# A change to a kernel

A Trainium2 kernel in Tile. Each change is traced through the code before it is run; then its result is given, and at the end why.

## The inputs

From the reference program:

~~~python
D_MODEL = 1024
BATCH = 1
SEQ = 512
DEPTH = 2
HEAD_DIM = 64
A_WIDTH = D_MODEL // 2
A_HEADS = A_WIDTH // HEAD_DIM
CHUNK = 128
B_WIDTH = D_MODEL // 2
CONV_WIDTH = 31
IN_WIDTH = 2 * A_WIDTH + 2 * B_WIDTH
ATTN_HEADS = D_MODEL // HEAD_DIM
DILATED_PATTERNS = ((128, 1), (512, 4), (2048, 16))
BLOCK = 128
ROPE_THETA = 10000.0
D_FF = 2816
FFN_CONV_WIDTH = 3
EPS = 1e-6
NEG = -1e30
NSA_Q_HEADS = 6
NSA_KV_HEADS = 2
NSA_HPG = NSA_Q_HEADS // NSA_KV_HEADS
NSA_WIDTH = NSA_Q_HEADS * HEAD_DIM
N_BRANCH = 3
NSA_KV_COLS = N_BRANCH * 2 * NSA_KV_HEADS * HEAD_DIM
CMP_BLOCK = 32
CMP_STRIDE = 16
CMP_HIDDEN = 64
SEL_BLOCK = 64
SEL_TOP_N = 16
WINDOW = 512
FORCE_SCORE = 1.0e4
GLA_HEADS = 6
GLA_DK = 32
GLA_DV = 64
GLA_WIDTH = GLA_HEADS * GLA_DV
GLA_GATE_RANK = 16
GLA_GATE_NORM = 16.0
GLA_CHUNK = 64
POOL_WINDOWS = (2, 4, 8, 16)
POOL_GROUPS = 4
POOL_GROUP = 64
POOL_WIDTH = POOL_GROUPS * POOL_GROUP
MIX_WIDTH = NSA_WIDTH + GLA_WIDTH + POOL_WIDTH
D_FF_2 = 4 * D_MODEL
def setup_inputs(seed=0):
    out = dict(first_inputs(seed))
    for name, value in second_inputs(seed + 1).items():
        if name != "x":
            out[name + "_2"] = value
    return out
def setup_inputs(seed=0):
    import zlib
    import numpy as np
    out = dict(_drawn_inputs(seed))
    spreads = {}
    factors = {'even_norm_g': 2.928,
     'even_b_in': 2.966,
     'even_v_ln_g': 8.0,
     'even_v_ln_b': 8.0,
     'even_b_s': 5.792,
     'even_conv_ln_g': 4.707,
     'even_conv_ln_b': 5.315,
     'odd_norm_g': 8.0,
     'ffn_norm_g': 2.909,
     'ffn_conv_b': 2.888,
     'cmp_pos_2': 22.687,
     'gla_b_gate_2': 8.0,
     'gla_norm_g_2': 23.32,
     'pool_scale_2': 22.406,
     'cmp_w1_2': 2.687}
    for name, (base, spread) in spreads.items():
        noise = np.random.default_rng([zlib.crc32(name.encode()), seed]).standard_normal(out[name].shape)
        drawn = base * np.exp(spread * noise) if base else spread * noise
        out[name] = jnp.asarray(drawn.astype(out[name].dtype))
    for name, factor in factors.items():
        out[name] = (out[name] * factor).astype(out[name].dtype)
    return out
~~~

## The kernel

This version passes the check below. Parts that the changes do not touch are left out, as marked.

~~~python
from collections import deque
from contextlib import ExitStack
import numpy as np
import concourse.bass as bass
import concourse.tile as tile
from concourse import mybir
from concourse._compat import with_exitstack
F32 = mybir.dt.float32
F32R = mybir.dt.float32r
AF = mybir.ActivationFunctionType
OP = mybir.AluOpType
S = 512
# ... lines 13 to 38 left out
    at = {}
# ... lines 40 to 62 left out
T_CMPK, T_CMPV, T_SLCK, T_WINK, T_Q, T_GQA, T_GKA, T_GB, T_PU, T_OG = 0, 1, 2, 3, 4, 7, 8, 9, 10, 12
# ... lines 64 to 80 left out
def _weights(inp):
    segs = []
    def add(name, w, pieces, per=8, order=None):
# ... lines 84 to 89 left out
        add(name, w, [piece(m, k) for m, k in mk], 8, order)
# ... lines 91 to 114 left out
    for l in range(2):
# ... lines 116 to 122 left out
        rows = sum([_r(t * 64, 64) + _r((3 + t) * 64, 64) for t in range(3)], []) + _r(384, 640)
# ... lines 124 to 134 left out
def _columns(inp):
# ... lines 136 to 160 left out
    for l in range(2):
        add(f"fw{l}", np.asarray(inp["ffn_conv_w"][l]).T.reshape(44, 128, 3).transpose(1, 0, 2).reshape(128, 132))
        add(f"fb{l}", cm(inp["ffn_conv_b"][l]))
        bg = np.asarray(inp["gla_b_gate_2"][l])
# ... lines 165 to 228 left out
def pack(inp):
# ... lines 230 to 239 left out
    rows = np.stack([inp["even_b_in"][0][512:1024], inp["even_v_ln_g"][0], inp["even_v_ln_b"][0]])
# ... lines 241 to 257 left out
        self.tiles = {}
# ... lines 259 to 294 left out
class Engine:
    def __init__(self, eng, name, clock):
        self.eng, self.name, self.clock = eng, name, clock
    def _cost(self, op, out, ins):
        n = out.free_size() if callable(out.free_size) else out.free_size
        if self.name == "PE":
# ... lines 301 to 303 left out
            rows = out.partition_size() if callable(out.partition_size) else out.partition_size
# ... lines 305 to 315 left out
    def __getattr__(self, op):
        fn = getattr(self.eng, op)
        def call(*a, **k):
            r = fn(*a, **k)
            if op == "dma_start":
                out = a[0]
                src = a[1]
# ... lines 323 to 325 left out
            aps = [x for x in a if hasattr(x, "free_size")] + [v for kk, v in k.items() if hasattr(v, "free_size") and kk != "accum_out"]
            outs = aps[:1] + ([k["accum_out"]] if k.get("accum_out") is not None else [])
# ... lines 328 to 331 left out
def tile_kernel(ctx, tc, aps, out, plan, where):
    nc = tc.nc
    clk = Clock()
    V, A, G, T = [Engine(e, n, clk) for e, n in ((nc.vector, "DVE"), (nc.scalar, "ACT"), (nc.gpsimd, "POOL"), (nc.tensor, "PE"))]
# ... lines 336 to 338 left out
    def f(ap):
        return ap.bitcast(F32)
# ... lines 341 to 350 left out
    rope_c, rope_s, mask = page("rope_c"), page("rope_s"), page("mask")
# ... lines 352 to 366 left out
    def fewer_pages(n):
        extra = lambda: [x for x in scr if not x[2]]
        no_extra.append(1)
# ... lines 370 to 400 left out
    def spawn(g):
        fast.append([g, clk.fin])
    def queue(g):
        wait.append([g, clk.fin])
    def later(fn, *deps):
# ... lines 406 to 409 left out
        fast.append([g(), max(clk.last(d) for d in deps)])
# ... lines 411 to 426 left out
    def pump():
        any_moved, moved = False, True
        while moved:
            with tc.high_priority(0):
                moved = step(fast)
            while wait and len(slow) < MAXSLOW[0]:
                slow.append(wait.popleft())
# ... lines 434 to 452 left out
    def take(n, dt=F32, base=False, spare=0):
        while not there(n + spare, base):
            yield
        return [new_page(dt, base) for _ in range(n)]
# ... lines 457 to 459 left out
    def give(*ps):
        for p in ps:
            s = slot.pop(id(p))[0]
            scr.append((*s[:3], clk.last(p)))
        order = sorted(scr, key=lambda s: s[3])
        scr.clear()
        scr.extend(order)
# ... lines 467 to 475 left out
    def bank_task(names):
        while not free_ring(names):
            yield
        return from_ring(free_ring(names))
# ... lines 480 to 482 left out
    def free_bank(b):
        rings[owner[id(b)]].append((b, clk.last(b)))
# ... lines 485 to 489 left out
    for name, width, per, n, order in plan:
        for i in order:
            uses.append((len(blocks) + i // per, i % per * width, width))
        for b in range(-(-n // per)):
            blocks.append((name, b, min(per, n - b * per) * width))
    last_use = {}
    for i, u in enumerate(uses):
        last_use[u[0]] = i
    wpos = {"dma": 0, "split": 0, "step": 0, "block": -1}
# ... lines 499 to 503 left out
    def w_split():
        i = wpos["split"]
# ... lines 506 to 511 left out
        A.copy(h, s)
        wpos["split"] += 1
        def low():
            lows.pop(i)
            V.tensor_tensor(wlo[i % NHI][:, :w], s, f(h), OP.subtract)
# ... lines 517 to 520 left out
    def w_next():
# ... lines 522 to 524 left out
        while wpos["split"] <= min(max(bi, wpos["block"]) + LS, len(blocks) - 1):
            i = wpos["split"]
# ... lines 527 to 534 left out
    def mm3(o, lh, ll, rh, rl, start, stop):
        T.matmul(o, lh, rh, start=start, stop=False, skip_group_check=True)
        T.matmul(o, lh, rl, start=False, stop=False, skip_group_check=True)
        T.matmul(o, ll, rh, start=False, stop=stop, skip_group_check=True)
    ORDERED = {"qk": "VA", "tc0": "V", "tc1": "V", "na0": "V", "na1": "V"}
    engine = dict(V=nc.vector, A=nc.scalar, G=nc.gpsimd, T=nc.tensor)
    region = []
    def part():
# ... lines 543 to 545 left out
        if n in ORDERED:
            region.append(tc.manual_schedule(engines={engine[e].engine for e in ORDERED[n]}))
# ... lines 548 to 550 left out
    HALF = (slice(0, 256), slice(256, 512))
    def dense_t(seq, xh, xl, flag, on_done, ring="D", share=False):
# ... lines 553 to 558 left out
        cnt, bank = {}, {}
        for m, k, h in seq:
# ... lines 561 to 567 left out
            cs = slice(0, 512) if h is None else HALF[h]
# ... lines 569 to 573 left out
    def dense_n(width, flag, on_done, ring="DPOS"):
        part()
        bk = [bank_now(ring) for _ in range(NT)]
        for k in range(8):
# ... lines 578 to 580 left out
            for t in range(NT):
                sl = slice(t * 128, (t + 1) * 128)
# ... lines 583 to 586 left out
    def split(h, l, src):
        A.copy(h, src)
        yield
        V.tensor_tensor(l, src, f(h), OP.subtract)
    def rms_part(tag, m, g, adder=None):
        XH[m], XL[m] = yield from take(2, F32R, True)
        A.activation(XH[m], X[m], AF.Identity, scale=g)
# ... lines 594 to 596 left out
        V.scalar_tensor_tensor(XL[m], X[m], g, f(XH[m]), OP.mult, OP.subtract)
# ... lines 598 to 601 left out
    def stats(b, c0, src, start, stop):
        for t in range(src.shape[-1] // 128):
            T.matmul(b[:, c0 + 2 * t:c0 + 2 * t + 2], src[:, t * 128:(t + 1) * 128], ones[:, :2],
                     start=start and t == 0, stop=stop,
                     skip_group_check=True)
    def spread(b, v):
        for t in range(v.shape[-1] // 2):
            T.matmul(b[:, t * 128:(t + 1) * 128], v[:, 2 * t:2 * t + 1].to_broadcast([128, 128]), ident, start=True, stop=True,
                     skip_group_check=True)
    def rms_rstd(tag, nat=False):
        yield from until(*[(tag, m) for m in range(8)])
        b = yield from bank_task("G")
        stats(b, 0, sqacc, True, True)
        yield
        A.activation(small[:, 0:8], b[:, 0:8], AF.Sqrt, scale=1.0 / D, bias=col("eps6"))
# ... lines 617 to 619 left out
        b = yield from bank_task("G")
        spread(b, small[:, 0:8])
        yield
        A.copy(rstd, b)
# ... lines 624 to 640 left out
    class Norm:
        def __init__(self, X, n, eps, key, cs, shared, rings, centred=True, inbank=False):
# ... lines 643 to 647 left out
            shared["users"].append(self)
# ... lines 649 to 652 left out
        def bank(self):
            s = self.sh
            if not s["asked"]:
                s["asked"] = True
                s["bank"] = yield from bank_task("G")
# ... lines 658 to 660 left out
        def sums(self, c, src, stop):
            stats(self.sh["bank"], self.c0 + c, src, self.sh["fresh"], stop)
            self.sh["fresh"] = False
        def first(self, m):
            self.early.append(m)
# ... lines 666 to 670 left out
            b = yield from bank_task(self.rings[0])
# ... lines 672 to 675 left out
            if not self.inbank:
# ... lines 677 to 679 left out
                A.copy(self.C, b[:, :self.w])
# ... lines 681 to 685 left out
        def less_centre(self, b, start=False):
            T.matmul(b, cmat, self.accr[:, :self.w], start=start, stop=True, skip_group_check=True)
# ... lines 688 to 746 left out
        def finish(self):
            self.moments()
            yield
            self.r = yield from bank_task(self.rings[0])
            spread(self.r, self.cols[3])
            if self.centred:
                self.nd = yield from bank_task(self.rings[1])
# ... lines 754 to 757 left out
        def moments(self):
# ... lines 759 to 761 left out
            if self.centred:
                V.tensor_scalar(dl, b[:, c0 + 8:c0 + 8 + nt], 1.0 / feats, None, OP.mult)
                V.tensor_tensor(va, dl, dl, OP.mult)
                V.scalar_tensor_tensor(va, b[:, c0 + 16:c0 + 16 + nt], 1.0 / feats, va, OP.mult, OP.subtract)
            else:
                V.tensor_scalar(va, b[:, c0 + 16:c0 + 16 + nt], 1.0 / feats, None, OP.mult)
            A.activation(rs, va, AF.Sqrt, bias=col(self.eps))
# ... lines 769 to 799 left out
    for i in range(WARM):
        T.matmul(b[:, 0:128], cmat, cmat, start=True, stop=True)
    free_bank(b)
    V.tensor_scalar(cmat, ones, -1.0 / 256, None, OP.mult)
    def even():
# ... lines 805 to 808 left out
        with tc.tile_pool(name="even", bufs=1) as ep:
# ... lines 810 to 815 left out
            with tc.issue_after(G.tensor_copy(small[:, 77:78], X[7][:, 0:1]).ins):
# ... lines 817 to 820 left out
                G.dma_start(mask, aps["tabs"][4])
                for h in range(8):
                    G.dma_start(bs[64 * (h % 2):64 * (h % 2) + 64, h // 2, :], aps["b_s"][h].partition_broadcast(64))
            C, U, VN, E = {}, {}, {}, {}
# ... lines 825 to 834 left out
            def zb_done(m, b):
                j, s = divmod(m, 2)
                def go():
# ... lines 838 to 843 left out
                    if s == 1:
                        A.activation(p, p, AF.Sigmoid, bias=col("b_in", 12 + j))
# ... lines 846 to 851 left out
            def conv(j):
# ... lines 853 to 855 left out
                for tap in range(31):
                    src, w = hp[j][:, 2 + tap:514 + tap], cst[:, w0 + tap:w0 + tap + 1]
                    if j == 0:
                        if tap == 0:
                            A.activation(c, src, AF.Identity, scale=w, bias=col("cb", j))
                        else:
                            t = ring[tap % 3]
                            A.activation(t, src, AF.Identity, scale=w)
                            G.tensor_tensor(c, c, t, OP.add)
                    elif tap == 0:
                        V.tensor_scalar(c, src, w, col("cb", j), OP.mult, OP.add)
                    else:
                        V.scalar_tensor_tensor(c, src, w, c, OP.mult, OP.add)
# ... lines 869 to 873 left out
            def conv_pe(j):
# ... lines 875 to 879 left out
                b = yield from bank_task("O")
                for n in range(7, -1, -1):
                    o = 28 - 4 * n
                    for g in range(4):
                        w = wd[2 * (j - 2) + g // 2]
                        c = 256 * (g % 2) + 32 * n
                        T.matmul(b[32 * g:32 * g + 32, o:512], w[:, c:c + 32], R[g][:, 0:512 - o], start=n == 7, stop=n == 0,
                                 skip_group_check=True, tile_position=(0, 32 * g))
# ... lines 888 to 890 left out
                A.activation(C[j], b, AF.Identity, bias=col("cb", j))
# ... lines 892 to 894 left out
            def conv_out():
                nm = Norm(C, 4, "eps6", "cln", slice(0, 512), new_shared(), "PO")
# ... lines 897 to 905 left out
                for j in range(4):
                    nm.apply(j)
                    A.activation(C[j], C[j], AF.Silu, scale=col("clg", j), bias=col("clb", j))
                    MH[4 + j], ML[4 + j] = yield from take(2, F32R)
                    yield from split(MH[4 + j], ML[4 + j], C[j])
# ... lines 911 to 913 left out
            def v_done(t, b):
                def go():
                    yield from until((tag, "rstd"))
                    p, = yield from take(1)
                    VN[t] = p
# ... lines 919 to 925 left out
                    A.activation(st[:, 0:1], st[:, 7:8], AF.Sqrt, bias=col("eps6"))
                    yield
                    V.reciprocal(st[:, 0:1], st[:, 0:1])
                    V.tensor_scalar(p, p, st[:, 6:7], st[:, 0:1], OP.subtract, OP.mult)
# ... lines 930 to 933 left out
            def u_done(j, b):
                def go():
# ... lines 936 to 938 left out
                    A.activation(p, p, AF.Gelu_apprx_tanh, bias=col("b_in", j))
                    yield
                    yield from until(*[("v", t) for t in range(NT)])
                    mb = yield from bank_task("S")
                    for c in range(NT):
                        for e in range(2):
                            h = 2 * j + e
                            T.matmul(mb[64 * e:64 * e + 64, c * 128:(c + 1) * 128], VN[c][:, h * 64:h * 64 + 64],
                                     ws[:, h * 128:(h + 1) * 128], start=True, stop=True, skip_group_check=True)
# ... lines 948 to 956 left out
                    yield from split(MH[j], ML[j], q)
# ... lines 958 to 969 left out
            drop(VN, MH, ML)
        for k in range(8):
            done.discard(("mix", k))
    def ffn(l, nxt, gname, nat):
        tag = f"f{l}"
        with tc.tile_pool(name=f"ffn{l}", bufs=1) as fp:
# ... lines 976 to 980 left out
            for gi, (a, b_) in enumerate(FG1):
                E = {}
                def up_done(m, b, a=a, E=E, gi=gi):
# ... lines 984 to 986 left out
                    def go():
# ... lines 988 to 994 left out
                        A.activation(c, u[:, 4:516], AF.Identity, scale=cst[:, w0 + 2:w0 + 3], bias=col(f"fb{l}", ch))
# ... lines 996 to 1003 left out
                        else:
# ... lines 1005 to 1008 left out
                            yield from split(MH[j], ML[j], c)
# ... lines 1010 to 1015 left out
                    drop(XH, XL)
                df = lambda k, h, gi=gi: (tag, gi, k)
                if gname is None and gi == len(FG1) - 1:
                    ev = norm_block(nxt, "fin_g", None, "eps6")
                    for seq in _seq_last(n):
                        dense_t(seq, MH, ML, df, ev)
                else:
# ... lines 1023 to 1051 stand in the diff
        T.matmul(O["bank"][e][:, c0:512], values, pt, start=O["first"][e], stop=O["left"] <= 2, skip_group_check=True)
        O["first"][e] = False
        O["left"] -= 1
    def open_out(O):
        if not O["asked"]:
            O["asked"] = True
            if O["turn"] is not None:
                yield from until(O["turn"])
            first = yield from bank_task("O")
            O["bank"] = first, (yield from bank_task("O"))
        while O["bank"] is None:
            yield
    def close_out(O, flag):
        while O["left"]:
# ... lines 1066 to 1068 left out
        for e in range(2):
            A.copy(o[ROWS[e]], O["bank"][e][ROWS[1 - e]])
        yield
        for e in range(2):
            V.tensor_tensor(o[ROWS[e]], O["bank"][e][ROWS[e]], o[ROWS[e]], OP.add)
            free_bank(O["bank"][e])
        yield
        yield from split(h, lo, o)
        give(o)
        done.add(flag)
        return h, lo
    SPARE = 4
    stat = [page(f"stat{i}", 32) for i in range(4)]
    units = [0]
    def parts(p, n):
# ... lines 1084 to 1090 stand in the diff
        P = [[pg[2 * e + 1][:, 384:512], pg[4][:, 256 * e:256 * e + 256], pg[2 * e + 1][:, 0:384], pg[2 * e]] for e in range(2)]
        st = [sv[:, 16 * e:16 * e + 16] for e in range(2)]
        rows = ROWS
# ... lines 1094 to 1113 stand in the diff
        for e in range(2):
            V.reciprocal(st[e][:, 12:16], st[e][:, 8:12])
            if gate is not None:
                V.tensor_tensor(st[e][:, 12:16], st[e][:, 12:16], gate(e), OP.mult)
            for i in (3, 2, 1, 0):
                G.tensor_scalar(P[e][i], P[e][i], st[e][:, 12 + i:13 + i], 0.0, OP.mult, OP.add)
        yield from open_out(O)
        left = [6]
        def values(grp, e, c, b):
            ph, pl = yield from take(2, F32R)
            A.copy(ph[:, :c], b[:, :c])
            yield
            V.tensor_tensor(pl[:, :c], b[:, :c], f(ph[:, :c]), OP.subtract)
            free_bank(b)
            yield
            for part in (ph, pl):
                c = 0
                for j in grp:
                    w = 512 - 128 * j
                    add_out(O, e, vsel(e, j), part[:, c:c + w], j * 128)
# ... lines 1134 to 1136 left out
        for grp in ((0,), (1, 3), (2,)):
            for e in range(2):
                while max(clk.last(pg[2 * e + 1]), clk.last(pg[2 * e])) > clk.now + LEAD:
                    yield
                b = yield from bank_task("PS")
                c = 0
                for j in grp:
                    for i in range(j, 4):
                        T.transpose(b[:, c:c + 128], P[e][i][:, j * 128:(j + 1) * 128], ident)
# ... lines 1146 to 1162 left out
    def odd(xp):
# ... lines 1164 to 1166 left out
        QK = {}
# ... lines 1168 to 1173 left out
        VN = {}
        pend = [0]
        def split_values(t, g, src, scale):
            pages = VN[t, 2 * g], VN[t, 2 * g + 1] = yield from take(2, F32R)
            views = [(src.rearrange("p (i a e c) -> p i a e c", i=2, a=2, e=2)[:, i, :, e], parts(pages[i], 2), e)
                     for i in range(2) for e in range(2)]
            for x, (hi, _), e in views:
                A.activation(hi[e], x, AF.Copy, scale=scale)
            yield
            for x, (hi, lo), e in views:
                V.scalar_tensor_tensor(lo.rearrange("p a (e c) -> p a e c", e=2)[:, :, e], x, scale, f(hi[e]),
                                       OP.mult, OP.subtract)
            done.add(("vo", t, g))
        def v_done(g):
            def ev(t, b):
                def go():
# ... lines 1190 to 1195 left out
                    raw, = yield from take(1)
                    A.activation(raw, b, AF.Copy, scale=r)
                    free_bank(b)
                    yield from until(("o", "mix", 3))
                    give(VN.pop((t, 0)), VN.pop((t, 1)))
                    yield from split_values(t, g, raw, 1.0)
                    give(raw)
# ... lines 1203 to 1215 stand in the diff
            def go():
                yield from until((tag, "tabs"))
                while pend[0] > PEND:
                    yield
# ... lines 1220 to 1229 stand in the diff
                    give(d)
                    pend[0] += 1
                    queue(heads(p))
            spawn(go())
        xf = lambda k, h: (tag, k)
        for g in range(2):
# ... lines 1236 to 1241 left out
        drop(VN)
        fewer_pages(NEXTRA)
    def layer2(l, lp):
        tag = f"h{l}"
        cw1 = lp.tile([128, 2, 1024], F32, name="cw1")
        cw2 = lp.tile([64, 128], F32, name="cw2")
        cpos = lp.tile([128, 32], F32, name="cpos")
        wg2 = lp.tile([16, 256], F32, name="wg2")
        pw = lp.tile([128, 256], F32, name="pw")
# ... lines 1251 to 1259 left out
        G.dma_start(rope_c, aps["tabs"][2])
        G.dma_start(rope_s, aps["tabs"][3])
        G.dma_start(mask, aps["tabs"][5])
        scanm = rstd
        G.dma_start(scanm, aps["tabs"][6])
        nat = lp.tile([128, 4, 48], F32, name="nat")
# ... lines 1266 to 1272 stand in the diff
        NV, GV = grab(4, F32R), grab(4)
        mixf = lambda k, h=0: (tag, "mix", k)
        MIXH, MIXL = MH, ML
        def na_done(t, b):
            def go():
                hi, lo = parts(NV[t], 2)
                src = b[:, 0:256].rearrange("p (a e c) -> p a e c", a=2, e=2)
                for e in range(2):
                    A.copy(hi[e], src[:, :, e])
                A.copy(nat[:, t, 18:34], b[:, 274:290])
# ... lines 1283 to 1285 left out
                for e in range(2):
                    V.tensor_tensor(lo[:, :, e], src[:, :, e], f(hi[e]), OP.subtract)
# ... lines 1288 to 1290 left out
        def nb_done(t, b):
            def go():
                A.copy(GV[t][:, 0:384], b[:, 0:384])
# ... lines 1294 to 1299 left out
        def gla_gates():
            yield from until(*[(tag, "na", t) for t in range(4)])
            b = yield from bank_task("G")
            for t in range(4):
                T.transpose(b[0:16, 128 * t:128 * t + 128], nat[:, t, 18:34], ident)
            lr, = yield from take(1)
            yield
            A.copy(lr[0:16, :], b[0:16, :])
            free_bank(b)
            zen = []
            for hf in range(2):
                z, e, n = yield from take(3)
                zen.append((z, e, n))
                b = yield from bank_task("G")
                T.matmul(b, wg2[:, 128 * hf:128 * hf + 128], lr[0:16, :], start=True, stop=True)
                yield
                bg = col(f"bg{'AB'[hf]}{l}")
                A.activation(e, b, AF.Abs, bias=bg)
                V.tensor_scalar(n, b, bg, 0.0, OP.add, OP.min)
                free_bank(b)
            for z, e, n in zen:
                A.activation(e, e, AF.Exp, scale=-1.0)
            for z, e, n in zen:
                A.activation(e, e, AF.Ln, bias=1.0)
            for z, e, n in zen:
                yield
                V.tensor_tensor(n, n, e, OP.subtract)
                V.tensor_tensor_scan(z, scanm, n, 0.0, OP.mult, OP.add)
                z3 = z.rearrange("p (c t) -> p c t", c=8)
                V.tensor_tensor(n.rearrange("p (c t) -> p c t", c=8), z3[:, :, 63:64].to_broadcast([128, 8, 64]), z3, OP.subtract)
            yield
            for hf, (z, e, n) in enumerate(zen):
                A.activation(n, n, AF.Exp, scale=1.0 / 16.0)
                A.activation(e, z, AF.Exp, scale=1.0 / 16.0 if hf == 0 else col("sgn"))
                V.tensor_copy(decay[:, hf, :], e[:, 63:512:64])
                if hf == 0:
                    A.activation(z, z, AF.Exp, scale=-1.0 / 16.0)
# ... lines 1337 to 1359 left out
        def gla_main():
            yield from until(*[(tag, "gla", m) for m in (T_GQA, T_GKA, T_GB)])
            yield from until(*[(tag, "gv", t) for t in range(4)])
            for t in range(4):
                b = yield from bank_task("G")
                T.transpose(b[:, 0:128], GL["kA"][:, 128 * t:128 * t + 128], ident)
                T.transpose(b[:, 128:192], GL["kB"][64:128, 128 * t:128 * t + 128], ident[64:128, 64:128])
                yield
                for hf in range(2):
                    hs = slice(64 * hf, 64 * hf + 64)
                    A.copy(kend[hs, 2 * t + hf, :], b[hs, 0:192])
                free_bank(b)
            sA, sB = yield from take(2)
            for n, (s, heads, r) in enumerate(((sA, (0, 1, 2, 3), 128), (sB, (4, 5), 64))):
                b = yield from bank_task("G")
                b4 = b.rearrange("p (c v) -> p c v", c=8)
                for c in range(7):
                    for i, h in enumerate(heads):
                        T.matmul(b4[32 * i:32 * i + 32, c, :], kend[:, c, 32 * h:32 * h + 32],
                                 GV[c // 2][:, 64 * h:64 * h + 64], start=True, stop=True,
                                 skip_group_check=True, tile_position=(0, 32 * i))
                yield
                for c in range(7):
                    dst = s[0:r, 64 * c + 64:64 * c + 128]
                    if c == 0:
                        V.tensor_copy(dst, b4[0:r, c, :])
                    else:
                        V.scalar_tensor_tensor(dst, s[0:r, 64 * c:64 * c + 64], decay[0:r, n, c:c + 1], b4[0:r, c, :],
# ... lines 1388 to 1390 left out
            for p in range(3):
                hq = [(GL["qA"], GL["iA"], sA, slice(32 * h, 32 * h + 32)) if h < 4 else
                      (GL["qB"], GL["kB"], sB, slice(32 * (h - 4), 32 * (h - 4) + 32)) for h in (2 * p, 2 * p + 1)]
                at = yield from take(2)
                for e in range(2):
                    q, kk, s, hr = hq[e]
                    b = yield from bank_task("G")
                    for t in range(4):
                        ck = slice(128 * t, 128 * t + 128)
                        T.matmul(b[:, ck], kk[hr, ck], q[hr, ck], start=True, stop=True, skip_group_check=True,
# ... lines 1401 to 1407 left out
                b = yield from bank_task("G")
                for t in range(4):
                    for e in range(2):
                        h = 2 * p + e
                        T.matmul(b[64 * e:64 * e + 64, 128 * t:128 * t + 128], GV[t][:, 64 * h:64 * h + 64],
                                 at[e][:, 128 * t:128 * t + 128], start=t == 0, stop=False, skip_group_check=True,
                                 tile_position=(0, 64 * e))
                for c in range(1, 8):
                    for e in range(2):
                        q, kk, s, hr = hq[e]
                        T.matmul(b[64 * e:64 * e + 64, 64 * c:64 * c + 64], s[hr, 64 * c:64 * c + 64],
                                 q[hr, 64 * c:64 * c + 64], start=False, stop=c == 7,
                                 skip_group_check=True, tile_position=(hr.start, 64 * e))
# ... lines 1421 to 1428 left out
                b = yield from bank_task("G")
                for t in range(4):
                    T.matmul(b[:, 2 * t:2 * t + 2], sq[:, 128 * t:128 * t + 128], bones, start=t == 0, stop=t == 3,
                             skip_group_check=True)
                A.activation(st, b[:, 0:8], AF.Sqrt, scale=1.0 / 64.0, bias=col("eps6"))
# ... lines 1434 to 1436 left out
                b = yield from bank_task("G")
                for t in range(4):
                    for e in range(2):
                        T.matmul(b[64 * e:64 * e + 64, 128 * t:128 * t + 128],
                                 st[:, 2 * t + e:2 * t + e + 1].to_broadcast([128, 64]), ident, start=True, stop=True,
                                 skip_group_check=True, tile_position=(0, 64 * e))
# ... lines 1443 to 1446 left out
                yield from split(MIXH[3 + p], MIXL[3 + p], o)
# ... lines 1448 to 1460 left out
        def pu_in(i, b):
            def go():
                if i:
                    yield from until((tag, "pu", i - 1))
                u, s, s2 = [lp.tile([128, 528], F32, name=f"pl{i}{n}", tag=f"pl{n}") for n in range(3)]
                for z in (u, s, s2):
                    G.memset(z[:, 0:16], 0.0)
                A.copy(u[:, 16:528], b)
                free_bank(b)
                yield
                hl = slice(64, 128)
# ... lines 1472 to 1484 left out
                V.scalar_tensor_tensor(p, w[:, 16:528], col("iw", i), u[:, 16:528], OP.mult, OP.subtract)
                ic = cst[:, where["ic"] + 16 * i:where["ic"] + 16 * i + 16]
                V.tensor_tensor(p[:, 0:16], w[:, 16:32], ic, OP.mult)
                V.tensor_tensor(p[:, 0:16], p[:, 0:16], u[:, 16:32], OP.subtract)
                done.add((tag, "pu", i))
                yield
                bb = yield from bank_task("G")
                T.matmul(bb, pw[:, 128 * i:128 * i + 128], p, start=True, stop=True)
                yield
                A.activation(p, bb, AF.Copy, scale=col(f"ps{l}", i))
# ... lines 1495 to 1497 left out
                yield from split(MIXH[6 + i], MIXL[6 + i], p)
# ... lines 1499 to 1501 left out
        NS = {}
        def compress(s, t2):
            g16 = yield from take(2)
            gt = [p.rearrange("p (r g n) -> p r g n", r=8, g=2) for p in g16]
            for g in range(2):
                for hf in range(2):
                    src = t2[g][:, 16 * hf:16 * hf + 496].rearrange("p (n r two) -> p r n two", n=31, two=2)[:, :, :, 0]
                    V.tensor_tensor(gt[hf][:, :, g, 0:31], src,
# ... lines 1510 to 1512 left out
            b = yield from bank_task("G")
            for rr in range(16):
                T.matmul(b[0:64, 0:62].rearrange("p (g n) -> p g n", g=2), cw1[:, s, 64 * rr:64 * rr + 64],
# ... lines 1516 to 1520 left out
            V.memset(hid[0:64, 0:64], 0.0)
            A.activation(h2[:, :, 0:31], b[0:64, 0:62].rearrange("p (g n) -> p g n", g=2), AF.Gelu_apprx_tanh)
            free_bank(b)
            yield
            b = yield from bank_task("G")
            if s == 0:
# ... lines 1527 to 1536 stand in the diff
                             skip_group_check=True)
                yield
                for g in range(2):
                    A.copy(vcb[32 * g:32 * g + 31, 192 * g:192 * g + 64], b[0:31, 64 * g:64 * g + 64])
                yield
                for g in range(2):
                    V.tensor_tensor(vcb[32 * g:32 * g + 31, 64 + 64 * g:128 + 64 * g], b[0:31, 64 * g:64 * g + 64],
                                    f(vcb[32 * g:32 * g + 31, 192 * g:192 * g + 64]), OP.subtract)
# ... lines 1545 to 1547 left out
        def kv_in(m, b):
            def go():
                if m == T_CMPV:
                    src = b
                else:
                    d, t = yield from take(2)
                    yield from rope(b, rope_c, rope_s, shuf, d, t)
                    src = d
                yield
                if m in (T_CMPK, T_CMPV):
                    t2 = yield from take(2)
                    for g in range(2):
                        A.copy(t2[g][0:64, :], src[64 * g:64 * g + 64, :])
                        A.copy(t2[g][64:128, 0:511], src[64 * g:64 * g + 64, 1:512])
                        V.memset(t2[g][64:128, 511:512], 0.0)
                    if m == T_CMPV:
                        free_bank(b)
                    else:
                        give(src)
# ... lines 1567 to 1573 stand in the diff
                        if t:
                            queue(nsa(t))
                        for br in range(2):
                            queue(unit(t, br))
                        if not t:
# ... lines 1579 to 1585 stand in the diff
        def gates(t, g, br):
            return nat[:, :, (g * 9 + t * 3 + br)]
        def nsa(t):
# ... lines 1589 to 1599 stand in the diff
            p3 = pc[:, 0:256].rearrange("p (i g n) -> p i g n", i=4, g=2)
# ... lines 1601 to 1607 stand in the diff
            V.tensor_scalar(tm, mx, -0.1 * BIG, None, OP.is_gt)
            V.tensor_tensor(mx, mx, tm, OP.mult)
            V.tensor_tensor(f3, f3, mx.unsqueeze(2).to_broadcast([128, 8, 32]), OP.subtract)
            yield
            A.activation(pc[:, 0:256], pc[:, 0:256], AF.Exp, scale=0.125)
            yield
# ... lines 1614 to 1621 left out
            b = yield from bank_task("P")
            for i in range(4):
                T.transpose(b[0:64, 128 * i:128 * i + 128], pc[:, 64 * i:64 * i + 64], ident)
            yield
            A.copy(ph[0:64, :], b[0:64, :])
            yield
            V.tensor_tensor(pl[0:64, :], b[0:64, :], f(ph[0:64, :]), OP.subtract)
            free_bank(b)
            yield
            yield from open_out(O)
            for e in range(2):
                for part in (ph, pl):
                    add_out(O, e, vcb[:, 128 * e:128 * e + 128], part[0:64, :])
            give(pc, ph, pl)
# ... lines 1636 to 1642 stand in the diff
            MIXH[t], MIXL[t] = yield from close_out(O, mixf(t))
            give(*NS[T_Q + t])
        def t_done(m, b):
            if m in (T_GQA, T_GKA, T_GB):
                gla_in(m, b)
            elif m in (T_PU, T_PU + 1):
                pu_in(m - T_PU, b)
# ... lines 1650 to 1655 left out
        dense_n(290, xf, na_done)
        spawn(gla_gates())
        dense_t(SEQ_T2A[1], XH, XL, xf, t_done)
        dense_n(384, xf, nb_done)
        dense_t(SEQ_T2B, XH, XL, xf, t_done)
        drop(XH, XL)
        dense_t(SEQ_OUT2[0], MIXH, MIXL, mixf, add_part(ALPHA))
# ... lines 1663 to 1669 stand in the diff
        nms = [Norm(X, 8, key, (tag, h), HALF[h], sh, ("PO", "SS")[h], bname is not None, inbank) for h in range(2)]
        def fin(h):
            nm, cs = nms[h], HALF[h]
            yield from until(((tag, h), "ready"))
            left = [8]
            def operand(m):
                x = X[m][:, cs]
                bias = {} if bname is None else dict(bias=col(bname, m))
                if to_out:
                    A.activation(x, x, AF.Identity, scale=col(gname, m), **bias)
# ... lines 1680 to 1684 left out
                A.activation(XH[m][:, cs], x, AF.Identity, scale=col(gname, m), **bias)
# ... lines 1686 to 1688 left out
                V.tensor_tensor(XL[m][:, cs], x, f(XH[m][:, cs]), OP.subtract)
# ... lines 1690 to 1704 left out
        def ev(m, b, h=None):
            def go():
# ... lines 1707 to 1712 left out
                cs = slice(0, 512) if h is None else HALF[h]
                V.tensor_tensor(X[m][:, cs], X[m][:, cs], b[:, cs], OP.add)
                free_bank(b)
                if inbank and m == h == 0:
                    A.activation(small[:, 79:80], X[0][:, 0:1], AF.Sqrt, bias=col(key), scale=0.0)
# ... lines 1718 to 1736 left out
    def mlp2(l, nxt):
        tag = f"m{l}"
        for gi, (a, b_) in enumerate(FG2):
            def up_done(j, b, gi=gi):
                def go():
# ... lines 1742 to 1748 left out
                    yield from split(MH[j], ML[j], c)
# ... lines 1750 to 1765 left out
    with tc.tile_pool(name="odd", bufs=1) as xp:
        odd(xp)
    ffn(1, "h0", None, False)
    for l in range(2):
        with tc.tile_pool(name=f"l2{l}", bufs=1) as lp:
            layer2(l, lp)
# ... lines 1772 to 1775 left out
def kernel(**inputs):
# ... lines 1777 to 1792 left out
    return _np.ascontiguousarray(_np.asarray(y).reshape(D, S).T.reshape(1, S, D))
~~~

## The check

Each version is built for the chip and then run in the instruction-level simulator with its race detector on. The run must end, and the outputs must be finite and agree with the reference within bounds. A version can fail by a data race, a semaphore race, a deadlock, NaN or inf, wrong values, a read of memory that it has not written, or a refusal by the build. The simulator fills memory that was never written with NaN and refuses most reads of bytes that still belong to an earlier tile. Tile gives a tile its slot at its first write; tiles of one tag take their slots in the order in which the code first writes them, while other ready work may be reordered; a deadlock over slots is found when the kernel is built.

## Change 1, to the kernel above

~~~diff
--- before.py
+++ after.py
@@ -1023,29 +1023,10 @@
                     dense_t(_seq_down(n), MH, ML, df, residual(nxt, gname, gi == len(FG1) - 1, nat))
                 drop(MH, ML)
     ROWS = [slice(0, 64), slice(64, 128)]
-    def stack_q(src):
-        q = yield from take(2, F32R)
-        for e in range(2):
-            A.copy(q[e][ROWS[e]], src[ROWS[e]])
-        yield
-        for e in range(2):
-            V.tensor_tensor(q[e][ROWS[1 - e]], src[ROWS[e]], f(q[e][ROWS[e]]), OP.subtract)
-        yield
-        return q
-    def stack_k(src):
-        kh = yield from take(2, F32R)
-        kl = yield from take(2, F32R)
-        for e in range(2):
-            A.copy(kh[e][ROWS[e]], src[ROWS[e]])
-        yield
-        for e in range(2):
-            V.tensor_tensor(kl[e][ROWS[e]], src[ROWS[e]], f(kh[e][ROWS[e]]), OP.subtract)
-            A.copy(kh[e][ROWS[1 - e]], src[ROWS[e]])
-        yield
-        for e in range(2):
-            A.copy(kl[e][ROWS[1 - e]], f(kl[e][ROWS[e]]))
-        yield
-        return kh, kl
+    def halves(src):
+        h, l = yield from take(2, F32R)
+        yield from split(h, l, src)
+        return h, l
     def new_out(n, turn):
         return dict(bank=None, asked=False, first=[True, True], left=n, turn=turn)
     def add_out(O, e, values, pt, c0=0):
@@ -1084,7 +1065,7 @@
         v = p.rearrange("p (a b) -> p a b", b=256)[:, 0:n]
         hi = [v[:, :, 192 * e:192 * e + 64] for e in range(2)]
         return hi, v[:, :, 64:192]
-    def attention(q, kh, kl, vsel, scale, gate, O):
+    def attention(q, k, vsel, scale, gate, O):
         pg = yield from take(5, spare=SPARE)
         sv = stat[units[0] % len(stat)]
         units[0] += 1
@@ -1094,20 +1075,22 @@
         exps = [0]
         def soft(e, i):
             s = st[e]
-            A.activation(P[e][i], P[e][i], AF.Exp, bias=s[:, 4 + i:5 + i], scale=scale, accum_out=s[:, 8 + i:9 + i])
+            A.activation(P[e][i], P[e][i], AF.Exp, bias=s[:, 4 + i:5 + i], scale=-1.0, accum_out=s[:, 8 + i:9 + i])
             yield
             exps[0] += 1
+        (qh, ql), (kh, kl) = q, k
         for i in (3, 2, 1, 0):
             w = (i + 1) * 128
+            b = []
             for e in range(2):
-                b = yield from bank_task("SP")
-                qi = q[e][:, i * 128:(i + 1) * 128]
-                T.matmul(b[:, :w], qi, kh[e][:, :w], start=True, stop=False)
-                T.matmul(b[:, :w], qi, kl[e][:, :w], start=False, stop=True)
+                b.append((yield from bank_task("SP")))
+            for n, (x, y) in enumerate(((qh, kh), (qh, kl), (ql, kh))):
+                for e in range(2):
+                    T.matmul(b[e][:, :w], x[rows[e], i * 128:(i + 1) * 128], y[rows[e], :w], start=n == 0, stop=n == 2)
+            for e in range(2):
                 s = st[e]
-                V.tensor_tensor_reduce(P[e][i], b[:, :w], mask[:, 512 - w:], 1.0, -3.0e38, OP.add, OP.max, s[:, i:i + 1])
-                free_bank(b)
-                V.tensor_scalar(s[:, 4 + i:5 + i], s[:, i:i + 1], -scale, None, OP.mult)
+                V.tensor_tensor_reduce(P[e][i], b[e][:, :w], mask[:, 512 - w:], -scale, 3.0e38, OP.add, OP.min, s[:, 4 + i:5 + i])
+                free_bank(b[e])
                 spawn(soft(e, i))
         while exps[0] < 8:
             yield
@@ -1203,13 +1186,13 @@
                 spawn(go())
             return ev
         def heads(p):
-            q, (kh, kl) = QK[p]
+            q, k = QK[p]
             g, c = divmod(p, 2)
             yield from until(*[("vo", t, g // 2) for t in range(4)])
             O = new_out(16, ("o", "mix", p - 1) if p else None)
-            yield from attention(q, kh, kl, lambda e, j: VN[j, g][:, 256 * c + 128 * e:256 * c + 128 * e + 128], 0.125, None, O)
+            yield from attention(q, k, lambda e, j: VN[j, g][:, 256 * c + 128 * e:256 * c + 128 * e + 128], 0.125, None, O)
             pend[0] -= 1
-            give(*q, *kh, *kl)
+            give(*q, *k)
             MH[p], ML[p] = yield from close_out(O, ("o", "mix", p))
         def qk_done(m, b):
             p, s = divmod(m, 2)
@@ -1220,10 +1203,10 @@
                 d, t = yield from take(2)
                 yield from rope(b, rope_c, rope_s, shuf, d, t)
                 if s == 0:
-                    QK[p] = [(yield from stack_q(d))]
+                    QK[p] = [(yield from halves(d))]
                     give(d)
                 else:
-                    k = yield from stack_k(d)
+                    k = yield from halves(d)
                     while p not in QK:
                         yield
                     QK[p].append(k)
@@ -1266,7 +1249,7 @@
         kend = lp.tile([128, 8, 192], F32, name="kend")
         G.memset(kend, 0.0)
         decay = lp.tile([128, 2, 8], F32, name="decay")
-        kct = lp.tile([128, 2, 2, 32], F32R, name="kct")
+        kct = lp.tile([128, 2, 32], F32R, name="kct")
         vcb = lp.tile([64, 256], F32R, name="vcb")
         V.memset(f(vcb), 0.0)
         shuf = _r(8, 8) + _r(0, 8) + _r(16, 16)
@@ -1527,10 +1510,11 @@
                 T.matmul(b[0:64, 0:64], cw2[:, 0:64], hid[0:64, 0:64], start=True, stop=True)
                 yield
                 bg = b[0:64, 0:64].rearrange("p (g n) -> p g n", g=2)
-                for r in ROWS:
-                    A.copy(kct[r, 0], bg)
-                V.tensor_tensor(kct[0:64, 1], bg, f(kct[0:64, 0]), OP.subtract)
-                A.copy(kct[64:128, 1], f(kct[0:64, 1]))
+                for g, r in enumerate(ROWS):
+                    A.copy(kct[r, 0], bg[:, g])
+                yield
+                for g, r in enumerate(ROWS):
+                    V.tensor_tensor(kct[r, 1], bg[:, g], f(kct[r, 0]), OP.subtract)
             else:
                 for g in range(2):
                     T.matmul(b[0:31, 64 * g:64 * g + 64], hid[0:64, 32 * g:32 * g + 31], cw2[:, 64:128], start=True, stop=True,
@@ -1567,7 +1551,7 @@
                     spawn(compress(0 if m == T_CMPK else 1, t2))
                 else:
                     if m >= T_Q:
-                        NS[m] = yield from stack_q(src)
+                        NS[m] = yield from halves(src)
                         t = m - T_Q
                         NS["O", t] = new_out(36, mixf(t - 1) if t else None)
                         spawn(finish(t))
@@ -1579,7 +1563,7 @@
                             queue(nsa(t))
                         done.add((tag, "kv", m))
                     else:
-                        NS[m] = yield from stack_k(src)
+                        NS[m] = yield from halves(src)
                         done.add((tag, "kv", m))
                     give(src)
             spawn(go())
@@ -1589,11 +1573,13 @@
             q, O = NS[T_Q + t], NS["O", t]
             yield from until((tag, "cmp", 0), (tag, "cmp", 1), *[(tag, "na", tt) for tt in range(4)])
             b = yield from bank_task("G")
-            b4 = [b[:, 256 * g:256 * g + 256].rearrange("p (i w n) -> p i w n", i=4, w=2) for g in range(2)]
-            for g in range(2):
-                for i in range(4):
-                    T.matmul(b4[g][:, i], q[g][:, 128 * i:128 * i + 128], kct[:, :, g, :], start=g == 0 and i == 0, stop=True,
-                             skip_group_check=True)
+            b = b, (yield from bank_task("SP"))
+            b4 = [b[g][:, 0:256].rearrange("p (i w n) -> p i w n", i=4, w=2) for g in range(2)]
+            for i in range(4):
+                for g, r in enumerate(ROWS):
+                    qs = slice(128 * i, 128 * i + 128)
+                    T.matmul(b4[g][:, i], q[0][r, qs], kct[r], start=i == 0, stop=False, skip_group_check=True)
+                    T.matmul(b4[g][:, i, 0], q[1][r, qs], kct[r, 0], start=False, stop=True, skip_group_check=True)
             pc, = yield from take(1)
             ph, pl = yield from take(2, F32R)
             yield
@@ -1601,7 +1587,7 @@
             for g in range(2):
                 V.tensor_tensor(p3[:, :, g, :], b4[g][:, :, 0], mcmp, OP.add)
                 V.tensor_tensor(p3[:, :, g, :], b4[g][:, :, 1], p3[:, :, g, :], OP.add)
-            free_bank(b)
+                free_bank(b[g])
             f3 = pc[:, 0:256].rearrange("p (x n) -> p x n", x=8)
             mx, tm, sm = pc[:, 256:264], pc[:, 264:272], pc[:, 272:280]
             V.tensor_reduce(mx, f3, mybir.AxisListType.X, OP.max)
@@ -1636,7 +1622,7 @@
         def unit(t, br):
             O = NS["O", t]
             yield from until((tag, "kv", (T_SLCK, T_WINK)[br]), *[(tag, "na", tt) for tt in range(4)])
-            yield from attention(NS[T_Q + t], *NS[(T_SLCK, T_WINK)[br]], lambda e, j: NV[j][:, 256 * br + 128 * e:256 * br + 128 * e + 128],
+            yield from attention(NS[T_Q + t], NS[(T_SLCK, T_WINK)[br]], lambda e, j: NV[j][:, 256 * br + 128 * e:256 * br + 128 * e + 128],
                                  0.125, lambda e: gates(t, e, 1 + br), O)
         def finish(t):
             O = NS["O", t]
@@ -1663,7 +1649,7 @@
         dense_t(SEQ_OUT2[1], MIXH, MIXL, mixf, norm_block(f"m{l}", f"ln1_g{l}", f"ln1_b{l}", "eps5", inbank=True))
         drop(MH, ML)
         for m in (T_SLCK, T_WINK):
-            give(*NS[m][0], *NS[m][1])
+            give(*NS[m])
         give(*NV, *GV)
     def norm_block(tag, gname, bname, key, to_out=False, inbank=False):
         sh = new_shared()
~~~

### Trace

1. The diff in order, without judgement.
   - `stack_q` and `stack_k` become `halves`: two F32R pages, filled by `split`.
   - `attention` takes `q, k` as (high, low) pairs. It holds two "SP" banks per `i`, runs three K=64 matmuls per head, and gives `tensor_tensor_reduce` the factor `-scale` and `min`. The Exp scale becomes -1.0.
   - `heads`, `qk_done`, `unit`, `kv_in` and the final `give` follow the new pair form.
   - `kct` goes from [128,2,2,32] to [128,2,32], with the group in the partition halves.
   - `compress` fills that layout.
   - `nsa` uses a G bank for g=0 and an SP bank for g=1.

2. `halves`: are both pages written over every row that is read? `A.copy(h, src)` covers [128,512], and after the yield `V.tensor_tensor(l, src, f(h), OP.subtract)` covers the same. Later reads in `attention` are `x[rows[e], ...]` and `y[rows[e], :w]` with w ≤ 512. Both inputs of the subtract are full pages starting at partition 0, so they share a quadrant. `src` is given back only after both instructions have been issued, and Tile tracks their reads. Every byte has a writer under its new name.

3. Algebra for head e=0. The old `q[0]` held high on rows 0-63 and low on rows 64-127, while `kh[0]` and `kl[0]` repeated head 0 on both halves. The sum was qh·kh + ql·kh + qh·kl + ql·kl. The new pairs are `(qh, kh), (qh, kl), (ql, kh)`. For e=1 the rows are 64-127 of both source pages, the same head as before. Only low times low is dropped, the same term that `mm3` drops. The numerical change is negligible.

4. Matmul shapes and flags. At i=3, w=512: stationary [64,128], moving [64,512], output [128,512] fp32, exactly one 2 KiB bank. At i=2, w=384, and at i=0, w=128. For each bank, n=0 has start, n=1 accumulates, and n=2 has stop. The order is e=0, e=1, e=0, e=1 and so on. Does the second start clear the first head's bits? The Trainium skill's page on PSUM says that `first_mm` clears only the bank holding the output. `b[0]` and `b[1]` come from separate `bank_task` results, both still held, so they are distinct banks.

5. Row tiles: e=0 starts at partition 0 and e=1 at partition 64, so the pairs may run together in the array. The same page says that different row tiles may not write one bank at the same time. Within `b[0]` all three matmuls use rows 0-63, and within `b[1]` rows 64-127. A bank passes to the next user only after its DVE reader, whose release Tile orders. No collision arises. No `tile_position` is passed; the kernel transposes `GL["kB"][64:128, ...]` without one too, so a row start of 64 is derived from the operand.

6. Softmax. Old: P = 1.0·(b+mask), s[i] = max, bias = -scale·s[i], and exp(scale·P + bias). New: P = -scale·(b+mask), with the minimum from 3.0e38 written to `s[:, 4 + i:5 + i]`. That minimum equals -scale·max, which is the old bias. Then exp(-1.0·P + bias) is exp(scale·(b+mask) - scale·max). This reads the fourth argument as a factor on the op0 result, a position held by 1.0 before; the Trainium skill does not say. With 0.125 a mask of about -1e30 becomes +1.25e29, below 3e38, and Exp gives 0. Is column `s[:, i]` still read? Later lines use 8:12 and 12:16 only. `soft` reads 4+i, written by the preceding DVE instruction on the same tile.

7. `kct` in `compress`. `bg` is [64, g, 32]. `A.copy(kct[r, 0], bg[:, g])` puts g=0 on partitions 0-63 and g=1 on 64-127, each [64,32]. Then `V.tensor_tensor(kct[r, 1], bg[:, g], f(kct[r, 0]), OP.subtract)` for g=1 has a PSUM input at partition 0 and an SBUF input at 64. Is that the different-quadrant hazard? The Trainium skill's VectorE page limits that to two SBUF tensor inputs, and only one input here is in SBUF. Column 31 comes from `hid`, which is set to zero first. All [128,2,32] elements are written.

8. `nsa` products, i=0, g=1: `q[0][64:128, 0:128]` against `kct[64:128]` as [64,2,32] into `b4[1][:, 0]`, [128,2,32]. This gives qh·kh at w=0 and qh·kl at w=1. Next `q[1]` against `kct[r, 0]` adds ql·kh into w=0. At i=3 the output columns are 192-255. Start is set only at i=0, once in each bank. For i=1..3 the bits of fresh columns are clear, so the first matmul overwrites and the second accumulates. Columns of w=1 never see stop; `last_mm` has no hardware effect and `skip_group_check` is set. The `gla_main` bank likewise has stop only at c=7. g=0 and g=1 use separate banks, so row tiles do not meet.

9. DVE reads `b4[g][:, :, 0]` and then `[:, :, 1]`, one PSUM input each, and then calls `free_bank(b[g])`. Each bank is freed once. The later `b = yield from bank_task("P")` rebinds after both are free.

10. Hold and wait: can `attention` hold one SP bank while another attention holds the last one? Both requests precede the matmuls, so a partial holder blocks until some S or P bank returns. With only two banks in S and P together, two tasks could block each other. With three or more and two such tasks, one gets its pair. The ring sizes and `MAXSLOW` are in left-out lines. `nsa` holds G while waiting for SP; no SP holder in `attention` waits for G, and `open_out` is reached only after all score banks are freed. No cycle is shown.

11. Pages: a key pair falls from four pages to two, and `give(*q, *k)` and `give(*NS[m])` return exactly two per pair. Query pages stay at two. `kct` shrinks by 256 bytes per partition. Page pressure only falls.

12. Weighing: no printed line gives wrong values, a missing write or a collision. The riskiest new access is the pair of concurrent row tiles at partitions 0 and 64, closed by `b.append((yield from bank_task("SP")))` run once for each head. The residual risk is bank hold-and-wait at the unseen ring sizes, then the factor's position in the reduce. The forecast is that the version will pass.

Verdict before the run: it passes the check (chance of passing: 82 in 100).

### Result

The version passed the check.

## Why change 1 passed

A near version failed with a data race:

~~~text
PsumBankConflict: PSUM bank conflict (core 0): PE WRITE(bank7_94) and the earlier PE WRITE(bank7_94) both use PSUM bank 7, partitions 0-31, and nothing orders them: the earlier instruction is PE instruction #5576 and engine PE is only synchronized with PE instructions through #5562. PSUM collision: two Tensor Engine matmuls from different row tiles (stationary operands at SBUF partitions 0 and 64, tiling mode 64x128) write the same PSUM bank quadrant (partitions 0-127 and 0-127) without ordering. The PE array runs different row tiles of one tiling mode concurrently; on trn2 this is NRT error 1004 (PSUM_COLLISION) at 4 or more fp32 columns per matmul and silently wrong sums at 1-2 columns.
[cut]
~~~

From that version to this one:

~~~diff
--- before.py
+++ after.py
@@ -1574,9 +1574,10 @@
             yield from until((tag, "cmp", 0), (tag, "cmp", 1), *[(tag, "na", tt) for tt in range(4)])
             b = yield from bank_task("G")
-            b4 = [b[:, 256 * g:256 * g + 256].rearrange("p (i w n) -> p i w n", i=4, w=2) for g in range(2)]
+            b = b, (yield from bank_task("SP"))
+            b4 = [b[g][:, 0:256].rearrange("p (i w n) -> p i w n", i=4, w=2) for g in range(2)]
             for i in range(4):
                 for g, r in enumerate(ROWS):
                     qs = slice(128 * i, 128 * i + 128)
-                    T.matmul(b4[g][:, i], q[0][r, qs], kct[r], start=g == 0 and i == 0, stop=False, skip_group_check=True)
+                    T.matmul(b4[g][:, i], q[0][r, qs], kct[r], start=i == 0, stop=False, skip_group_check=True)
                     T.matmul(b4[g][:, i, 0], q[1][r, qs], kct[r, 0], start=False, stop=True, skip_group_check=True)
             pc, = yield from take(1)
@@ -1587,5 +1588,5 @@
                 V.tensor_tensor(p3[:, :, g, :], b4[g][:, :, 0], mcmp, OP.add)
                 V.tensor_tensor(p3[:, :, g, :], b4[g][:, :, 1], p3[:, :, g, :], OP.add)
-            free_bank(b)
+                free_bank(b[g])
             f3 = pc[:, 0:256].rearrange("p (x n) -> p x n", x=8)
             mx, tm, sm = pc[:, 256:264], pc[:, 264:272], pc[:, 272:280]
~~~

The riskiest place is the score product in `nsa`. The old `stack_q` pages carried each group on all 128 rows, so `T.matmul(b4[g][:, i], q[g][:, 128 * i:128 * i + 128], kct[:, :, g, :], ...)` used the full row range and both groups could share one bank. With `halves`, group 0 contracts over partitions 0-63 and group 1 over 64-127, which makes them different row tiles.

The near version kept one bank, with `b[:, 256 * g:256 * g + 256]` as the two column halves. Its message reports two PE writes to PSUM bank 7 from "stationary operands at SBUF partitions 0 and 64, tiling mode 64x128", with nothing ordering them. Only the `nsa` bank lines differ, so the pair is likely a g=0 and a g=1 matmul there.

The deciding rule stands in the message and on the Trainium skill's PSUM page: different row tiles may not write one bank × quadrant at the same time; disjoint columns do not help. Here `b = b, (yield from bank_task("SP"))` gives each group its own bank, and `start=i == 0` opens each bank with its own clear. In `attention`, `b.append((yield from bank_task("SP")))` run for each head does the same.

On a chip. No chip run of this version is shown, and a pass in the simulator leaves that open.

The trace in hindsight. The forecast was right. Step 8 decided it: "g=0 and g=1 use separate banks, so row tiles do not meet"; step 5 gives the rule and applies it to `attention`. Step 12 ranks the `attention` pair as the riskiest access, while the near version broke in the `nsa` lines; both were checked.

Step 11 is right at "`kct` shrinks by 256 bytes per partition": [128,2,2,32] holds 128 four-byte elements per partition and [128,2,32] holds 64, so it shrinks from 512 to 256 bytes, by 256. 

Step 10 rested on ring sizes and `MAXSLOW` in left-out lines, and step 6 on a guess about the reduce's fourth argument. The pass settles both for this build and the checked values.

To carry over. When a change splits full-height TensorE contractions into operands starting at partitions 0 and 64, check that the two row tiles' outputs go to separate PSUM banks, each with its own start flag, or to separate quadrants, or that a wait or an explicit drain orders them; separate columns of one bank × quadrant are not enough.
